# A change to a kernel

A Trainium2 kernel in raw Bass. Each change is traced through the code before it is run; then its result is given, and at the end why.

## The inputs

From the reference program:

~~~python
D_MODEL = 1024
BATCH = 1
SEQ = 256
DEPTH = 1
N_MEM = 256
D_LRU = D_MODEL // 2
LRU_BLOCKS = 8
LRU_BLOCK_DIM = D_LRU // LRU_BLOCKS
CONV_WIDTH = 4
LRU_C = 8.0
D_ATTN = D_MODEL - D_LRU
ATTN_HEADS = 8
ATTN_HEAD_DIM = D_ATTN // ATTN_HEADS
MOBA_BLOCK = 256
MOBA_TOPK = 3
MOBA_Q_CHUNK = 16
D_IN = 2 * D_LRU + 3 * D_ATTN
CROSS_HEADS = 4
CROSS_HEAD_DIM = D_MODEL // CROSS_HEADS
PEER_KEYS = 128
PEER_EXPERTS = PEER_KEYS * PEER_KEYS
PEER_HEADS = 8
PEER_TOPK = 16
PEER_QDIM = 256
PEER_HALF = PEER_QDIM // 2
PEER_TOKEN_CHUNK = 128
PEER_V_SCALE = 0.5
EPS = 1e-6
NEG = -1e30
kernel_name = "hymba_rglru_moba_peer_block"
_drawn_inputs = setup_inputs
def setup_inputs(seed: int = 0) -> dict:
    key = jax.random.key(seed)
    ks = jax.random.split(key, 32)
    def normal(k, shape, scale):
        return jax.random.normal(k, shape, jnp.float32) * scale
    def gain(k, shape):
        return 1.0 + normal(k, shape, 0.02)
    L = DEPTH
    u_a = jax.random.uniform(ks[8], (L, D_LRU), jnp.float32, minval=0.9, maxval=0.999)
    p_a = u_a ** (1.0 / LRU_C)
    lru_lambda = jnp.log(p_a) - jnp.log1p(-p_a)
    return {
        "x": normal(ks[0], (BATCH, SEQ, D_MODEL), 1.0),
        "mem": normal(ks[1], (BATCH, N_MEM, D_MODEL), 1.0),
        "ln_mix_g": gain(ks[2], (L, D_MODEL)),
        "w_in": normal(ks[3], (L, D_MODEL, D_IN), D_MODEL ** -0.5),
        "conv_w": normal(ks[4], (L, CONV_WIDTH, D_LRU), CONV_WIDTH ** -0.5),
        "conv_b": normal(ks[5], (L, D_LRU), 0.01),
        "lru_wa": normal(ks[6], (L, LRU_BLOCKS, LRU_BLOCK_DIM, LRU_BLOCK_DIM), LRU_BLOCK_DIM ** -0.5),
        "lru_ba": normal(ks[7], (L, D_LRU), 0.01),
        "lru_wx": normal(ks[9], (L, LRU_BLOCKS, LRU_BLOCK_DIM, LRU_BLOCK_DIM), LRU_BLOCK_DIM ** -0.5),
        "lru_bx": normal(ks[10], (L, D_LRU), 0.01),
        "lru_lambda": lru_lambda,
        "gn_lru_g": gain(ks[11], (L, D_LRU)),
        "gn_attn_g": gain(ks[12], (L, D_ATTN)),
        "w_out": normal(ks[13], (L, D_MODEL, D_MODEL), D_MODEL ** -0.5),
        "ln_cross_g": gain(ks[14], (L, D_MODEL)),
        "ln_mem_g": gain(ks[15], (L, D_MODEL)),
        "w_cq": normal(ks[16], (L, D_MODEL, D_MODEL), D_MODEL ** -0.5),
        "w_ck": normal(ks[17], (L, D_MODEL, D_MODEL), D_MODEL ** -0.5),
        "w_cv": normal(ks[18], (L, D_MODEL, D_MODEL), D_MODEL ** -0.5),
        "w_co": normal(ks[19], (L, D_MODEL, D_MODEL), D_MODEL ** -0.5),
        "ln_ffn_g": gain(ks[20], (L, D_MODEL)),
        "peer_wq": normal(ks[21], (L, D_MODEL, PEER_HEADS * PEER_QDIM), D_MODEL ** -0.5),
        "peer_subkeys": normal(ks[22], (L, PEER_HEADS, 2, PEER_KEYS, PEER_HALF), PEER_HALF ** -0.5),
        "peer_u": normal(ks[23], (L, PEER_EXPERTS, D_MODEL), D_MODEL ** -0.5),
        "peer_v": normal(ks[24], (L, PEER_EXPERTS, D_MODEL), PEER_V_SCALE),
        "ln_final_g": gain(ks[25], (D_MODEL,)),
    }
def setup_inputs(seed=0):
    import zlib
    import numpy as np
    out = dict(_drawn_inputs(seed))
    spreads = {}
    factors = {'lru_ba': 8.0,
     'lru_bx': 6.934,
     'gn_lru_g': 2.789,
     'ln_cross_g': 7.406,
     'ln_mem_g': 6.05,
     'ln_final_g': 7.841,
     'ln_ffn_g': 8.0}
    for name, (base, spread) in spreads.items():
        noise = np.random.default_rng([zlib.crc32(name.encode()), seed]).standard_normal(out[name].shape)
        drawn = base * np.exp(spread * noise) if base else spread * noise
        out[name] = __import__('jax').numpy.asarray(drawn.astype(out[name].dtype))
    for name, factor in factors.items():
        out[name] = (out[name] * factor).astype(out[name].dtype)
    return out
~~~

## The kernel

This version passes the check below. Parts that the changes do not touch are left out, as marked.

~~~python
from contextlib import ExitStack
import concourse.bass as bass
from concourse import mybir
F32 = mybir.dt.float32
F32R = mybir.dt.float32r
U32 = mybir.dt.uint32
ALU = mybir.AluOpType
ACT = mybir.ActivationFunctionType
X = mybir.AxisListType.X
XY = mybir.AxisListType.XY
ds = bass.ds
P = 128
T, D = 256, 1024
TT, DC = T // P, D // P
LC = 4
HEADS, DH = 8, 64
CHEADS, CDH = 4, 256
PH, TOPK, KEYS = 8, 16, 128
# ... lines 19 to 22 left out
WCOL = 256
# ... lines 24 to 30 left out
UNITS = ([("w_in", WCOL * i, "cols") for i in range(8)] + [("w_in", WCOL * i, "rows") for i in range(8, 10)]
         + [("w_ck", WCOL * i, "cols") for i in range(4)] + [("w_cv", WCOL * i, "rows") for i in range(3)]
         + [("w_out", WCOL * i, "groups") for i in range(4)] + [("w_cv", WCOL * 3, "rows")]
         + [("w_cq", WCOL * i, "cols") for i in range(4)] + [("w_co", WCOL * i, "rows") for i in range(4)]
         + [("w_pq", WCOL * i, "cols") for i in range(8)])
U_LRU, U_GATE, U_Q, U_K, U_V, U_CK, U_CV, U_OUT, U_CV3, U_CQ, U_CO, U_PQ = 0, 2, 4, 6, 8, 10, 14, 17, 21, 22, 26, 30
NU = len(UNITS)
WRAW = 4
POOL_LOW = (U_CQ, U_PQ)
# ... lines 40 to 53 stand in the diff
SETS = ((0, 0, 64, 8), (0, 64, 64, 8), (1, 0, 32, 4), (1, 32, 32, 4))
BATCHES = ((0, 0, 1), (0, 1, 3), (0, 3, 5), (0, 5, PH), (1, 0, 3), (1, 3, PH))
EARLY = 2
PARTS0 = 14
# ... lines 58 to 64 stand in the diff
        def at(name, off, shape, dt=F32):
            return nc.alloc_sbuf_tensor_at(name, [P] + shape, dt, offset=base + off)
        def sem(name):
# ... lines 68 to 76 stand in the diff
        xt = at("xt", 136 * K, [DC, 2, T], F32R)
        raw = at("raw", 152 * K, [2, 2, D])
        hl = at("hl", 168 * K, [2, 2, D], F32R)
        hl2 = at("hl2", 128 * K, [2, D], F32R)
        hl3v = at("hl3v", 136 * K, [2, D], F32R)
        xr2 = at("xr2", 144 * K, [TT, D])
        m = 184 * K
        ident = at("ident", m, [P]); m += 512
        iota = at("iota", m, [P]); m += 512
# ... lines 86 to 89 left out
        hl3u = at("hl3u", m, [2, D], F32R)
        whl2 = at("whl2", m, [4, 2, DT], F32R)
        m += 8 * K
        whl = at("whl", m, [4, 2, DT], F32R)
        mask = at("mask", m, [3 * P])
        krow = at("krow", m, [TT, 3, P])
        zeros = at("zeros", m + 4 * K, [512])
        oh_i = at("oh_i", m, [2, GRP, P])
# ... lines 98 to 109 stand in the diff
        candw = at("candw", m + K, [256])
        eq = at("eq", m, [2, TOPK, TOPK])
        rwork = at("rwork", m + 2 * K, [P])
        topv = at("topv", m + 2 * K + 512, [3, TOPK])
        topi = at("topi", m + 2 * K + 704, [3, TOPK], U32)
        posu = at("posu", m + 2 * K + 896, [2, TOPK], U32)
        dest = at("dest", m + 3 * K + 512, [PH * TOPK])
        m += 4 * K + 512
        gate = at("gate", m, [WT]); m += 768
        widx = at("widx", m, [WT], U32); m += 768
        tcol = at("tcol", m, [8]); m += 32
# ... lines 121 to 123 left out
        mr = at("mr", 64 * K, [TT, D])
# ... lines 125 to 128 left out
        keys = at("keys", 80 * K, [2 * PH, KEYS])
        xs = at("xs", 88 * K, [TT, D])
# ... lines 131 to 134 left out
        qpt = at("qpt", 96 * K, [2 * PH, T])
        kct = at("kct", 112 * K, [DC, T])
        bd = at("bd", 120 * K, [2, LC, P])
        vc = at("vc", 120 * K, [TT, D])
        srow = at("srow", 112 * K, [TT * PH, 2, KEYS])
# ... lines 140 to 146 left out
        acc = ctx.enter_context(nc.psum_tensor("acc", [P, 4, 512], F32))
        SS, RS = 0, 16
        ND = 32
        SP = 48
# ... lines 151 to 153 left out
        s_par, s_mem, s_bd, s_keys, s_xd, s_xr2, s_out = (sem(n) for n in (
            "s_par", "s_mem", "s_bd", "s_keys", "s_residual_stored", "s_residual_back", "s_out"))
        s_x = [sem(f"s_x{i}") for i in range(TT)]
        s_w0, s_w0h, s_w0l, s_warm, s_yc = (sem(n) for n in ("s_w0_first", "s_w0_first_high", "s_w0_first_low", "s_warm", "s_y_chunk"))
        s_wr = [sem(f"s_wraw{i}") for i in range(WRAW)]
        s_wh, s_wl, s_wlp, s_wmm, s_weva, s_wevd = (sem(n) for n in ("s_w_high", "s_w_low", "s_w_low_pool", "s_w_mm", "s_w_evac_act", "s_w_evac_dve"))
        s_const = sem("s_const")
        s_sq, s_var, s_std, s_t0, s_res, s_xs, s_tr, s_th, s_tl = (sem(n) for n in (
            "s_squares", "s_variance", "s_deviation", "s_tile0_mm", "s_residual", "s_scaled", "s_transposed", "s_t_high", "s_t_low"))
        s_rcp = sem("s_reciprocal")
        s_pool, s_dve = sem("s_pool_chain"), sem("s_dve_chain")
        s_spe, s_spc = sem("s_softplus_exp"), sem("s_softplus_done")
        s_cv, s_lg, s_sg, s_at, s_b2, s_sqr, s_y = (sem(n) for n in (
            "s_conv", "s_lru_gate_mm", "s_lru_sigmoid", "s_lru_a_tanh", "s_lru_1ma2", "s_lru_sqrt", "s_lru_y"))
        s_gss, s_gad, s_gmm, s_gh, s_gl = (sem(n) for n in ("s_group_squares", "s_group_adds", "s_group_sums", "s_group_high", "s_group_low"))
        s_sc, s_mx, s_ex, s_pn, s_pt, s_pe, s_pv, s_pve = (sem(n) for n in (
            "s_scores", "s_att_max", "s_att_exp", "s_att_probs", "s_att_transposed", "s_att_probs_t", "s_att_pv", "s_att_out"))
        s_cl = sem("s_cross_low")
        s_ks, s_ke, s_rt, s_ge, s_gr = (sem(n) for n in (
            "s_key_scores", "s_key_rows", "s_routed", "s_gate_exp", "s_gates"))
        s_zero = sem("s_zeroed")
        s_sca = [sem(f"s_scattered{i}") for i in range(len(SETS))]
        s_kt, s_kte = sem("s_key_cols_mm"), sem("s_key_cols")
        s_oi, s_ojq, s_oja, s_gm, s_gw, s_fx = (sem(n) for n in (
            "s_onehot_i", "s_sq_distance", "s_onehot_j", "s_route_mm", "s_route_placed", "s_late_gelu_used"))
        s_wb = [sem(f"s_wmap{i}") for i in range(2)]
        s_wbp = [sem(f"s_wmap_first{i}") for i in range(2)]
# ... lines 181 to 188 stand in the diff
        s_ya, s_fs, s_ss, s_fd, s_fin = (sem(n) for n in ("s_y_added", "s_fin_squares", "s_fin_sums", "s_fin_dev", "s_fin"))
        s_fg, s_frc, s_fb, s_outa = (sem(n) for n in ("s_fin_gain", "s_fin_reciprocal", "s_fin_broadcast", "s_out_act"))
        def pcol(name, c, n=1):
            o = PAR[name][0] + c
            return pars[:, o:o + n]
        def rows(ap):
# ... lines 195 to 214 left out
        def set_ranks(ap, k):
            o = PH * sum(nr for _, _, _, nr in SETS[:k])
            return ap[:, o:o + PH * SETS[k][3]].rearrange("p (h r) -> p h r", h=PH)
        def batch_key(b):
            t, h0, h1 = BATCHES[b]
            return part_key(4 * (PH * t + h1) - 1)
        def eslot(k, part, second):
            return (hl[:, 0], hl[:, 1], hl2, hl3v if second else hl3u)[k][:, part]
        wz = wmap.rearrange("(p a n) o -> p a (n o)", p=P, n=512)
        wm = wmap.rearrange("(i j t) o -> i j (t o)", i=KEYS, t=WT)
        def ubank(j):
            return bank[j % 4] if j < WEAVE else bank[j % 2]
        def group_token(g):
            return HT + OT - GRP * (g + 1)
        def wslots(p):
            return (whl if p % 4 < 2 else whl2)[:, 2 * (p % 2):2 * (p % 2) + 2]
        def fma_step(c):
            return FMA0 + c * (KEYS - 4 - FMA0) // NSD
# ... lines 233 to 238 stand in the diff
        @block.sync
        def _(sp):
            for t in range(TT):
                sp.dma_start(xr[:, t], x[P * t:P * t + P, :]).then_inc(s_x[t], 16)
            sp.dma_start(pars[:], par).then_inc(s_par, 16)
            sp.dma_start(wraw[:, 0, 0:4], wd["w_in"][:, 0:4, 0:WCOL]).then_inc(s_w0, 16)
            sp.dma_start(wraw[:, 0, 4:8], wd["w_in"][:, 4:8, 0:WCOL]).then_inc(s_wr[0], 16)
            def unit(u):
                name, c0, _ = UNITS[u]
                if u >= WRAW:
                    wsplit(sp, u - WRAW)
                sp.dma_start(wraw[:, u % WRAW], wd[name][:, :, c0:c0 + WCOL]).then_inc(s_wr[u % WRAW], 16)
            unit(1)
            sp.dma_start(mr[:], rows(mem)).then_inc(s_mem, 16)
            for u in range(2, WRAW):
                unit(u)
            sp.wait_ge(s_const, 11)
            for k, src in enumerate((wa, wx)):
                for half in range(2):
                    q = slice(64 * half, 64 * half + 64)
                    sp.dma_start(bd[q, k, :, q], src[half::2].rearrange("m d e -> d m e")).then_inc(s_bd, 16)
            for u in range(WRAW, NU):
                unit(u)
                if u % 2 == 0 and u // 2 - U_CK // 2 in range(NZERO):
                    z = (u - U_CK) // 2
                    n = KEYS * WT // 512 // NZERO
                    sp.dma_start(wz[:, z * n:z * n + n], zeros[:].unsqueeze(1).broadcast_to([P, n, 512])).then_inc(s_zero, 16)
                if u == U_CO + 1:
                    sp.dma_start(keys[:], keys_t).then_inc(s_keys, 16)
            sp.wait_ge(s_pv, 8 + 4)
            for k in range(4):
                sp.dma_start(raw[:, k // 2, k % 2], u_t[k // 2][:, k % 2]).then_inc(s_raw[k], 16)
            sp.wait_ge(s_res, 2 * TT)
            sp.dma_start(rows(xres), xr[:]).then_inc(s_xd, 16)
            ad = adump.rearrange("(i j t) o -> i j (t o)", i=KEYS, t=NS)
            def dump(j0, j1):
                sp.wait_ge(s_ua, j1)
                sp.dma_start(ad[:, j0:j1], act_s[:, j0:j1]).then_inc(s_ad, 16)
# ... lines 277 to 282 stand in the diff
                    dump(96, 120)
            for k in range(4):
                sp.wait_ge(s_ul, KEYS - 4 + k + 1)
                sp.dma_start(raw[:, k // 2, k % 2], vd[k // 2][:, k % 2]).then_inc(s_raw[k], 16)
            def weights(p):
                sp.wait_ge(s_A, p - 1)
                sp.dma_start(wblk[:, p % 2], wm[:, WBK * p:WBK * p + WBK]).then_inc(s_wb[p % 2], 16)
            sp.wait_ge(s_rt, TT * PH)
            for k, (_, _, _, nr) in enumerate(SETS):
                sp.wait_ge(s_sca[k], 16 * nr * PH)
# ... lines 293 to 295 left out
            sp.wait_ge(s_um, KEYS)
            sp.dma_start(xr2[:], rows(xres)).then_inc(s_xr2, 16)
            for j in range(4, KEYS):
                sp.wait_ge(s_vl, j - 3)
                sp.dma_start(raw[:, j // 2 % 2, j % 2], vd[j // 2][:, j % 2]).then_inc(s_raw[j % 4], 16)
                if j % 2 and (j + 3) // 2 < NWB:
                    weights((j + 3) // 2)
            for c in range(0, DC, 2):
                sp.wait_ge(s_fin, c + 1)
                sp.dma_start(out[P * c:P * c + P, :], fin[:, c]).then_inc(s_out, 16)
            sp.wait_ge(s_out, 16 * DC // 2)
            sp.wait_ge(s_outa, 16 * DC // 2)
        @block.gpsimd
        def _(pool):
            nc.gpsimd.memset(bd[:].rearrange("p a b c -> p (a b c)"), 0.0).then_inc(s_const, 1)
            nc.gpsimd.memset(zeros[:], 0.0).then_inc(s_const, 1)
# ... lines 312 to 314 left out
            nc.gpsimd.affine_select(out=ident[:], in_=ident[:], compare_op=ALU.not_equal, fill=1.0, base=0,
                                    pattern=[[-1, P]], channel_multiplier=1).then_inc(s_const, 1)
            nc.gpsimd.affine_select(out=mask[:, 0:P], in_=mask[:, 0:P], compare_op=ALU.is_ge, fill=NEG, base=0,
                                    pattern=[[-1, P]], channel_multiplier=1).then_inc(s_const, 1)
            nc.gpsimd.affine_select(out=mask[:, P:3 * P], in_=mask[:, P:3 * P], compare_op=ALU.is_ge, fill=NEG, base=P,
                                    pattern=[[-1, 2 * P]], channel_multiplier=1).then_inc(s_const, 1)
            nc.gpsimd.iota(iota[:], pattern=[[1, P]], base=0, channel_multiplier=0,
                           allow_small_or_imprecise_dtypes=True).then_inc(s_const, 1)
            nc.gpsimd.memset(ones[:], 1.0).then_inc(s_const, 1)
            for t in range(TT):
                nc.gpsimd.iota(tcol[:, t:t + 1], pattern=[[1, 1]], base=P * t, channel_multiplier=1,
                               allow_small_or_imprecise_dtypes=True).then_inc(s_const, 1)
            nc.gpsimd.memset(tcol[:, 3:4], EPS).then_inc(s_const, 1)
            nc.gpsimd.memset(cx[:, :, 0:CONV - 1], 0.0).then_inc(s_const, 1)
            def add(dst, src):
                return nc.gpsimd.tensor_tensor(dst, dst, src, ALU.add)
            pool.wait_ge(s_gss, 1)
            add(r_[:, 0], r_[:, 1]).then_inc(s_gad, 1)
            add(r_[:, 2], r_[:, 3]).then_inc(s_gad, 1)
            pool.wait_ge(s_gad, 2)
            add(r_[:, 0], r_[:, 2]).then_inc(s_gad, 1)
            for c in range(1, LC):
                pool.wait_ge(s_gss, 1 + c + 1)
                pool.wait_ge(s_gad, 2 + c)
                add(i_[:, 0], i_[:, c]).then_inc(s_gad, 1)
# ... lines 340 to 344 left out
            for b, (t, h0, h1) in enumerate(BATCHES):
                pool.wait_ge(s_gr, b + 1)
                for h in range(h0, h1):
                    for k in (2 * t, 2 * t + 1):
                        nr = SETS[k][3]
                        if h:
                            pool.wait_ge(s_sca[k], 16 * nr * h)
                        for r in range(nr):
                            nc.gpsimd.indirect_dma_start(
                                out=wmap, out_offset=bass.IndirectOffsetOnAxis(ap=set_ranks(widx, k)[:, h, r:r + 1], axis=0),
                                in_=set_ranks(gate, k)[:, h, r:r + 1], in_offset=None, compute_op=ALU.add).then_inc(s_sca[k], 16)
            for k, (_, _, _, nr) in enumerate(SETS):
                pool.wait_ge(s_sca[k], 16 * nr * PH)
# ... lines 358 to 367 stand in the diff
                                             in_offset=bass.IndirectOffsetOnAxis(ap=idx_v[:, c:c + 1], axis=0)).then_inc(s_vg[c % NVG], 16)
        @block.scalar
        def _(act):
            def w_high(u):
                act.wait_ge(s_wr[u % WRAW], 16 * (u // WRAW + 1))
                if u >= 2:
# ... lines 374 to 380 left out
            def take_out(u):
                act.wait_ge(s_wmm, u + 1)
                dst = unit_dst(u)
                for k in range(2):
                    last = nc.scalar.activation(dst(k), acc[:, 2 * (u % 2) + k, 0:WCOL], ACT.Copy)
# ... lines 386 to 392 left out
            def squares(n, t, src, junk):
                nc.scalar.activation(junk[:, t], src[:, t], ACT.Square,
                                     accum_out=stat[:, SS + 2 * n + t:SS + 2 * n + t + 1]).then_inc(s_sq, 1)
            def split0(c0, c1):
                return nc.scalar.activation(wsp[:, 0, 0, c0:c1], wraw[:, 0, c0:c1], ACT.Copy)
            def t_high(k, gain, dst):
                for c in range(DC):
                    if c % 2 == 0:
                        act.wait_ge(s_tr, 4 * k + c // 2 + 1)
                    nc.scalar.activation(dst[:, c, 0], bank[c // 2][:, T * (c % 2):T * (c % 2) + T], ACT.Copy,
                                         scale=pcol(gain, c)).then_inc(s_th, 1)
            def unit_dst(u):
                def cols(dst, u0):
                    return lambda k: dst[:, 2 * (u - u0) + k]
                def token_rows(dst, u0):
                    return lambda k: dst[:, k, WCOL * (u - u0):WCOL * (u - u0) + WCOL]
                if u < U_GATE:
                    return lambda k: cx[:, 2 * u + k, CONV - 1:]
                for u1, f, dst, u0 in ((U_Q, cols, gel, U_GATE), (U_K, cols, qt, U_Q), (U_V, cols, ktt, U_K),
                                       (U_CK, token_rows, v_sb, U_V), (U_CV, cols, kct, U_CK), (U_OUT, token_rows, vc, U_CV), (U_CQ, token_rows, vc, U_CV3 - 3),
                                       (U_CO, cols, qct, U_CQ), (NU, cols, qpt, U_PQ)):
                    if u < u1:
                        return f(dst, u0)
# ... lines 416 to 432 left out
            act.wait_ge(s_const, 11)
# ... lines 434 to 462 left out
            def group_high(c):
                src, gain = (a_, "gn_lru") if c < LC else (ya, "gn_attn")
                nc.scalar.activation(mixt[:, c, 0], src[:, c % LC], ACT.Copy, scale=pcol(gain, c % LC)).then_inc(s_gh, 1)
# ... lines 466 to 564 left out
            def gate_exp(b):
                t, h0, h1 = BATCHES[b]
                act.wait_ge(s_rt, PH * t + h1)
# ... lines 568 to 575 left out
            def gelu(j):
# ... lines 577 to 579 left out
                if n:
                    if j >= ROUTE0 + 2:
                        act.wait_ge(s_fx, j - ROUTE0 - 1)
                    nc.scalar.activation(late[:, j % 2, 0:n], ubank(j)[:, DT - n:DT], ACT.Gelu)
                nc.scalar.activation(act_s[:, j], ubank(j)[:, DT:T], ACT.Gelu).then_inc(s_ua, 1)
            def onehots_j(g):
                t0, slot = group_token(g) - HT, g % 2
# ... lines 587 to 611 left out
            def a_high(p):
                act.wait_ge(s_A, p + 1)
                nc.scalar.activation(wslots(p)[:, :, 0], act_w[:, 2 * p:2 * p + 2], ACT.Copy).then_inc(s_Wh, 1)
            exps = EARLY
            for j in range(KEYS):
# ... lines 617 to 625 left out
                if j == WEAVE:
                    act.wait_ge(s_kt, 1)
                    nc.scalar.activation(kt3[:], bank[2][:, 0:3 * P].rearrange("p (a t) -> p a t", a=3)[:, :, HT:HT + OT], ACT.Copy).then_inc(s_kte, 1)
# ... lines 629 to 631 left out
                if j == KEYS - 3:
                    act.wait_ge(s_gw, NGRP)
# ... lines 634 to 638 left out
            act.wait_ge(s_fx, KEYS - ROUTE0)
# ... lines 640 to 645 left out
            for c in range(DC):
                act.wait_ge(s_al, c + 1)
                nc.scalar.activation(fin[:, c], vbank(c)[:, DT:T + DT], ACT.Copy).then_inc(s_ysp, 1)
# ... lines 649 to 653 left out
            nc.scalar.activation(fin_dev, acc[:, 0, 0:TT], ACT.Sqrt, bias=tcol[:, 3:4], scale=1.0 / D).then_inc(s_fd, 1)
# ... lines 655 to 658 left out
        def _(dve):
            V = nc.vector
            chain = [0]
            def link(ins):
                chain[0] += 1
                ins.then_inc(s_dve, 1)
                dve.wait_ge(s_dve, chain[0])
# ... lines 666 to 671 left out
            def tile_norm(n, t, src, dst):
                dve.wait_ge(s_sq, TT * n + t + 1 if n < 2 else 2 * TT + 5 * (n - 2) + 3 + t + 1)
                ss = stat[:, SS + 2 * n + t:SS + 2 * n + t + 1]
                if n >= 2:
                    link(V.tensor_reduce(ss, stat[:, QS + 4 * t:QS + 4 * t + 4], X, ALU.add))
                V.tensor_scalar(ss, ss, 1.0 / D, EPS, ALU.mult, ALU.add).then_inc(s_var, 1)
# ... lines 678 to 681 left out
                else:
                    link(V.reciprocal(rd, rd))
                    V.tensor_scalar(dst[:, t], src[:, t], rd, None, ALU.mult).then_inc(s_xs, 1)
            def t_low(k, gain, dst):
                for c in range(DC):
                    dve.wait_ge(s_th, DC * k + c + 2 - c % 2)
                    V.scalar_tensor_tensor(dst[:, c, 1], bank[c // 2][:, T * (c % 2):T * (c % 2) + T], pcol(gain, c),
                                           dst[:, c, 0].bitcast(F32), ALU.mult, ALU.subtract).then_inc(s_tl, 1)
# ... lines 690 to 695 left out
            V.scalar_tensor_tensor(c4(0), lam, -1.0, lam, ALU.mult, ALU.max).then_inc(s_spe, 1)
            def split0(c0, c1):
                return V.tensor_tensor(wsp[:, 0, 1, c0:c1], wraw[:, 0, c0:c1], wsp[:, 0, 0, c0:c1].bitcast(F32), ALU.subtract)
# ... lines 699 to 707 left out
            unit(1)
            for s in range(1, CONV):
                dve.wait_ge(s_cv, LC * s)
                for mch in range(LC):
                    V.scalar_tensor_tensor(cv_[:, mch], cx[:, mch, s:s + T], pcol("conv_w", LC * s + mch), cv_[:, mch],
                                           ALU.mult, ALU.add).then_inc(s_cv, 1)
# ... lines 714 to 719 stand in the diff
            link(V.reciprocal(z, z))
            link(V.tensor_tensor(z, z, e, ALU.mult))
            link(V.tensor_tensor(z2, z, z, ALU.mult))
            link(V.tensor_scalar(q, z2, 1.0 / 17, None, ALU.mult))
            for n in (15, 13, 11, 9, 7, 5, 3):
                link(V.scalar_tensor_tensor(q, q, 1.0 / n, z2, ALU.add, ALU.mult))
            link(V.scalar_tensor_tensor(q, q, 1.0, z, ALU.add, ALU.mult))
            link(V.tensor_scalar(z, lam, -1.0, 0.0, ALU.mult, ALU.max))
            link(V.scalar_tensor_tensor(sp8, q, 2.0, z, ALU.mult, ALU.add))
            V.tensor_scalar(sp8, sp8, -8.0, None, ALU.mult).then_inc(s_spc, 1)
# ... lines 730 to 733 left out
            link(V.tensor_tensor(i_[:], i_[:], cv_[:], ALU.mult))
            unit(6)
            dve.wait_ge(s_at, 1)
            link(V.tensor_tensor(r_[:], a_[:], a_[:], ALU.mult))
            V.scalar_tensor_tensor(th_[:], r_[:], 1.0, th_[:], ALU.add, ALU.mult).then_inc(s_b2, 1)
            unit(7)
            def normalise(n, widths):
# ... lines 741 to 743 left out
                link(V.reciprocal(stat[:, st + 4:st + 6], stat[:, st + 2:st + 4]))
                o = 0
                for t, wdt in enumerate(widths):
                    last = V.tensor_scalar(pbuf[:, slot, o:o + wdt], pbuf[:, slot, o:o + wdt], stat[:, st + 4 + t:st + 5 + t],
                                           None, ALU.mult)
                    o += wdt
                last.then_inc(s_pn, 1)
            def masked_max(h):
# ... lines 752 to 755 left out
                link(V.scalar_tensor_tensor(pbuf[:, slot, 0:3 * P], bank[SCB + slot][:, 0:3 * P], DH ** -0.5, mask[:],
                                            ALU.mult, ALU.add))
# ... lines 758 to 760 left out
            def head_out(h):
                half = slice(64 * (h % 2), 64 * (h % 2) + 64)
# ... lines 763 to 766 left out
            link(V.tensor_tensor(i_[:], i_[:], th_[:], ALU.mult))
# ... lines 768 to 770 left out
            for mch in range(LC):
                last = V.tensor_tensor_scan(r_[:, mch], a_[:, mch], i_[:, mch], 0.0, ALU.mult, ALU.add)
            link(last)
            dve.wait_ge(s_at, 2)
            normalise(1, (P, 2 * P))
            V.tensor_tensor(a_[:], r_[:], gel[:], ALU.mult).then_inc(s_y, 1)
            def group_low(c):
                src, gain = (a_, "gn_lru") if c < LC else (ya, "gn_attn")
                dve.wait_ge(s_gh, c + 1)
                V.scalar_tensor_tensor(mixt[:, c, 1], src[:, c % LC], pcol(gain, c % LC), mixt[:, c, 0].bitcast(F32),
                                       ALU.mult, ALU.subtract).then_inc(s_gl, 1)
# ... lines 782 to 801 left out
            V.tensor_scalar(stat[:, SS + 12:SS + 16], bank[OUB][:, T:T + 4], 1.0 / 512, EPS, ALU.mult, ALU.add).then_inc(s_var, 1)
# ... lines 803 to 805 left out
            def out_residual(u, t):
                c0 = WCOL * (u - U_OUT)
# ... lines 808 to 814 left out
            def cross_residual(u, t):
                c0 = WCOL * (u - U_CO)
# ... lines 817 to 834 left out
            def cross_max(h):
# ... lines 836 to 838 left out
                link(V.tensor_reduce(stat[:, st:st + 2], bank[SCB + n % 2][:].rearrange("p (t k) -> p t k", t=TT), X, ALU.max))
                dve.wait_ge(s_pt, n - 1)
                V.tensor_scalar(stat[:, st:st + 2], stat[:, st:st + 2], -CDH ** -0.5, None, ALU.mult).then_inc(s_mx, 1)
# ... lines 842 to 865 left out
            def split_low_halves(k, ready, have):
                dve.wait_ge(*have)
                for n in range(2):
                    q = slice(512 * n, 512 * n + 512)
# ... lines 870 to 872 left out
            def best16(src, work, k):
                link(V.max(topv[:, k, 0:8], src))
                link(V.match_replace(work, topv[:, k, 0:8], src, LOWEST))
                link(V.max(topv[:, k, 8:16], work))
                V.max_index(topi[:, k, 0:8], topv[:, k, 0:8], src)
                link(V.max_index(topi[:, k, 8:16], topv[:, k, 8:16], work))
            def route_part(n, part):
                t, h = n // PH, n % PH
                if part < 2:
                    if part == 0 and t == 0:
                        dve.wait_ge(s_ke, h + 1)
                    best16(srow[:, PH * t + h, part], rwork[:], part)
                elif part == 2:
                    link(V.tensor_tensor(cand[:].rearrange("p (a b) -> p a b", a=TOPK),
                                         topv[:, 0].unsqueeze(2).broadcast_to([P, TOPK, TOPK]),
                                         topv[:, 1].unsqueeze(1).broadcast_to([P, TOPK, TOPK]), ALU.add))
                    best16(cand[:], candw[:], 2)
                else:
                    V.tensor_scalar(posu[:, 0], topi[:, 2], 4, None, ALU.logical_shift_right)
                    link(V.tensor_scalar(posu[:, 1], topi[:, 2], 15, None, ALU.bitwise_and))
                    link(V.tensor_tensor(eq[:].rearrange("p a k b -> p (a k) b"),
                                         flat(posu[:]).unsqueeze(2).broadcast_to([P, 2 * TOPK, TOPK]),
                                         iota[:, 0:TOPK].unsqueeze(1).broadcast_to([P, 2 * TOPK, TOPK]), ALU.is_equal))
                    link(V.tensor_tensor(eq[:], eq[:], topi[:, 0:2].unsqueeze(2).broadcast_to([P, 2, TOPK, TOPK]), ALU.mult))
# ... lines 897 to 908 stand in the diff
                last_batch = b == len(BATCHES) - 1
# ... lines 910 to 916 stand in the diff
                to = dest[:, ks].rearrange("p (h k) -> p h k", k=TOPK)
                gs = stat[:, GS:GS + n]
                link(V.tensor_reduce(gs, ex, X, ALU.add))
# ... lines 920 to 927 stand in the diff
                        p, src, rs = slice(nt * r, nt * r + nt), slice(t0, t0 + nt), slice(nr * r, nr * r + nr)
                        V.tensor_copy(set_ranks(gate, k)[p, h0:h1], ex[src, :, rs])
                        last = V.tensor_copy(set_ranks(widx, k)[p, h0:h1], to[src, :, rs])
                last.then_inc(s_gr, 1)
            def onehots_i(g):
                t0, slot = group_token(g) - HT, g % 2
                if g >= 2:
                    dve.wait_ge(s_gm, g - 1)
                for k in range(GRP):
                    c = t0 + k
                    last = V.tensor_scalar(oh_i[:, slot, k], iota[:], kt3[:, 0, c:c + 1], kt3[:, 2, c:c + 1],
                                           ALU.is_equal, ALU.mult)
                last.then_inc(s_oi, 1)
            def place(g):
                dve.wait_ge(s_gm, g + 1)
                j0, c = ROUTE0 + 2 * g, P + group_token(g)
                dve.wait_ge(s_ua, j0)
                w = bank[2 + g % 2][:].rearrange("p (t j) -> p j t", t=GRP)
                aw = act_w[:, :, c:c + GRP]
                V.tensor_copy(aw[:, j0:KEYS], w[:, j0:KEYS])
                V.tensor_tensor(aw[:, 0:j0], w[:, 0:j0], aw[:, 0:j0], ALU.mult).then_inc(s_gw, 1)
            def late_gelu(j):
                n = placed(j)
                dve.wait_ge(s_gw, n // GRP)
                dve.wait_ge(s_ua, j + 1)
                V.tensor_tensor(act_w[:, j, DT - n:DT], act_w[:, j, DT - n:DT], late[:, j % 2, 0:n], ALU.mult).then_inc(s_fx, 1)
# ... lines 954 to 964 stand in the diff
                    gates(0)
                    route_parts(4, 5)
                else:
                    p0 = 2 * (u - U_PQ) - (u > U_PQ + 2)
                    route_parts(p0, p0 + 2)
# ... lines 970 to 976 left out
            def a_low(p):
                dve.wait_ge(s_Wh, p + 1)
                V.tensor_tensor(wslots(p)[:, :, 1], act_w[:, 2 * p:2 * p + 2], wslots(p)[:, :, 0].bitcast(F32), ALU.subtract).then_inc(s_Wl, 1)
            def weigh(p):
                if p < 2:
                    dve.wait_ge(s_wbp[p], 16)
                else:
                    dve.wait_ge(s_wb[p % 2], 16 * (p // 2))
# ... lines 985 to 1001 stand in the diff
                    split_low_halves(j % 4, s_ul, (s_uh, j + 5))
                elif j < KEYS - 4:
                    split_low(j % 4, s_ul, (s_uh, j + 5))
                elif j < KEYS - 1:
                    split_low(j % 4, s_vl, (s_vh, j + 5 - KEYS), second=True)
# ... lines 1007 to 1009 left out
                if parts < 4 * TT * PH and j == part_key(parts):
                    route_part(parts // 4, parts % 4)
                    parts += 1
                if j in range(ROUTE0, ROUTE0 + 2 * NGRP, 2):
                    place((j - ROUTE0) // 2)
                if placed(j):
# ... lines 1016 to 1021 stand in the diff
                    for p in range(2):
                        weigh(p)
                if j == KEYS - 3:
                    for p in range(2):
                        a_low(p)
# ... lines 1027 to 1032 left out
            for j in range(KEYS - 4):
# ... lines 1034 to 1038 left out
                if c < NSD and j == fma_step(c):
                    sparse_fma(c)
                    c += 1
            for c in range(DC):
                dve.wait_ge(s_ysp, c + 1)
                dve.wait_ge(s_yc, c + 1)
                V.tensor_tensor(fin[:, c, NS:T], vbank(c)[:, 0:DT], fin[:, c, NS:T], ALU.add).then_inc(s_ya, 1)
# ... lines 1046 to 1049 left out
            for c in range(DC):
                V.tensor_tensor(fin[:, c], fin[:, c], acc[:, 1, 0:T], ALU.mult).then_inc(s_fin, 1)
        @block.tensor
        def _(pe):
            def transposes(n, src, busy=0, u=0):
                for t in range(TT):
# ... lines 1056 to 1059 left out
                    for c in range(DC):
                        o = T * (c % 2) + P * t
                        last = pe.transpose(bank[c // 2][:, o:o + P], src[:, t, P * c:P * c + P], ident[:])
                        if t == 1 and c % 2:
                            last.then_inc(s_tr, 1)
            def unit(u, xin, fresh=None, part=(0, DC)):
# ... lines 1066 to 1071 left out
                kind = UNITS[u][2]
                wh, wl = wsp[:, u % 2, 0], wsp[:, u % 2, 1]
                for k in range(2):
                    q = slice(P * k, P * k + P)
                    groups = ((0, LC), (LC, DC)) if kind == "groups" else ((0, DC),)
                    for g, (c0, c1) in enumerate(groups):
                        dst = acc[:, 2 * (u % 2) + k, WCOL * g:WCOL * g + WCOL]
                        for c in range(max(c0, part[0]), min(c1, part[1])):
# ... lines 1080 to 1119 left out
            pe.wait_ge(s_const, 2)
            keep_busy(10, acc[:, 3], zeros[:, 0:P])
            pe.wait_ge(s_const, 11)
# ... lines 1123 to 1266 left out
            for j in range(WEAVE, KEYS):
# ... lines 1268 to 1270 left out
                if j == WEAVE:
                    pe.wait_ge(s_gr, len(BATCHES))
                    pe.wait_ge(s_ua, WEAVE)
                    for k in range(3):
                        last = pe.transpose(bank[2][:, P * k:P * k + P], krow[:, 1, k], ident[:])
                    last.then_inc(s_kt, 1)
                if j in range(ROUTE0, ROUTE0 + 2 * NGRP, 2):
                    route((j - ROUTE0) // 2)
            def v_key(k, first=False, final=False):
                vh, vl = eslot(k % 4, 0, True), eslot(k % 4, 1, True)
                whole = (whl if k % 8 < 4 else whl2)[:, k % 4]
                for c in range(DC):
                    if first and c == 4:
                        pe.wait_ge(s_ua, KEYS)
                        pe.wait_ge(s_gw, NGRP)
                    q = slice(P * c, P * c + P)
                    both = vbank(c).rearrange("p (a t) -> p a t", a=2)[:, :, 0:DT]
                    pe.matmul(both, vh[:, q], whole, start=first, stop=False, skip_group_check=True)
                    last = pe.matmul(both[:, 0], vl[:, q], whole[:, 0], start=False, stop=False, skip_group_check=True)
                    if final:
                        last.then_inc(s_al, 1)
                return last
            def v_chunk(k, c):
                vh, vl = eslot(k % 4, 0, True), eslot(k % 4, 1, True)
                ah, al = whl2[:, k % 4, 0], whl2[:, k % 4, 1]
                q = slice(P * c, P * c + P)
                for a, b in ((ah, vh), (al, vh), (ah, vl)):
                    last = pe.matmul(vbank(c)[:, 0:DT], b[:, q], a, start=False, stop=False, skip_group_check=True)
                return last
            def square_sum(c):
                pe.wait_ge(s_fs, c + 1)
                for t in range(TT):
                    last = pe.matmul(acc[:, 0, t:t + 1], ysq[:, c, P * t:P * t + P], ones[:, 0:1], start=c == 0 and t == 0,
                                     stop=c == DC - 1, skip_group_check=True)
                return last
            def seed():
                pe.wait_ge(s_xr2, 16)
                for c in range(DC):
                    for t in range(TT):
                        pe.matmul(vbank(c)[:, P * t:P * t + P], xr2[:, t, P * c:P * c + P], ident[:], start=False, stop=False,
                                  skip_group_check=True)
# ... lines 1312 to 1319 stand in the diff
                v_key(j, first=j == 0).then_inc(s_vm, 1)
            seed()
            with pe.Fori(1, KEYS // 8 - 1) as it:
                for k in range(8):
                    pe.wait_ge(s_vl, it * 8 + (k + 1))
                    pe.wait_ge(s_Wl, it * 4 + (k // 2 + 1))
# ... lines 1326 to 1345 left out
            for t in range(TT):
                last = pe.matmul(acc[:, 1, P * t:P * t + P], fin_rec[:, t:t + 1].broadcast_to([P, P]), ident[:],
                                 start=True, stop=True, skip_group_check=True)
            last.then_inc(s_fb, 1)
def kernel(**inputs):
# ... lines 1351 to 1356 left out
    par = np.concatenate([
        chunks(i["ln_mix_g"][0], DC), chunks(i["ln_mem_g"][0], DC), chunks(i["ln_cross_g"][0], DC), chunks(i["ln_ffn_g"][0], DC),
        chunks(i["gn_lru_g"][0], LC), chunks(i["gn_attn_g"][0], LC), chunks(i["ln_final_g"], DC), chunks(i["conv_w"][0], LC), chunks(i["conv_b"][0], LC),
        chunks(i["lru_ba"][0], LC), chunks(i["lru_bx"][0], LC), chunks(i["lru_lambda"][0], LC)], axis=1)
    u_t = i["peer_u"][0].reshape(KEYS, KEYS // 2, 2, DC, P).transpose(1, 4, 2, 3, 0).reshape(KEYS // 2, P, 2, D)
    keys_t = i["peer_subkeys"][0].reshape(2 * PH, KEYS, P).transpose(2, 0, 1)
    arrays = {
        "x": i["x"][0], "mem": i["mem"][0], "par": par, "wa": i["lru_wa"][0], "wx": i["lru_wx"][0],
        "w_in": i["w_in"][0], "w_ck": i["w_ck"][0], "w_cv": i["w_cv"][0], "w_out": i["w_out"][0], "w_cq": i["w_cq"][0],
        "w_co": i["w_co"][0], "w_pq": i["peer_wq"][0], "keys_t": keys_t, "u_t": u_t, "v": i["peer_v"][0],
    }
    arrays = {k: np.ascontiguousarray(a) for k, a in arrays.items()}
    nc = bacc.Bacc("TRN2", target_bir_lowering=False, num_devices=1)
# ... lines 1370 to 1378 stand in the diff
~~~

## The check

Each version is built for the chip and then run in the instruction-level simulator with its race detector on. The run must end, and the outputs must be finite and agree with the reference within bounds. A version can fail by a data race, a semaphore race, a deadlock, NaN or inf, wrong values, a read of memory that it has not written, or a refusal by the build. The simulator fills memory that was never written with NaN and refuses most reads of bytes that still belong to an earlier tile. The race detector takes semaphore waits and drains, with what follows from them, as order. Queue order serves between TensorE's matmuls and transposes, except in the row-tile case below; on another engine it does not order a compute instruction's write after an earlier compute instruction's read, whatever the distance. It also counts as data races, when nothing orders them, two engines on one PSUM bank and 32-partition quadrant, reads included; two matmuls from different row tiles of one tiling mode into one bank and quadrant; and two Pool instructions in which different Q7 cores both read or both write the same 16 partitions, the cores being counted from each operand's start partition. A wait on an engine's compute instruction covers its earlier compute instructions. Most reads of SBUF or PSUM bytes last written under another tensor's name are refused, padding included.

## Change 1, to the kernel above

~~~diff
--- before.py
+++ after.py
@@ -40,14 +40,17 @@
 ACT_SCALED = ((2, 1), (3, 0))
 DVE_EVAC = set(range(U_OUT, U_CV3)) | set(range(U_CO, U_PQ))
 GRP = 4
-NS = 32
+NS, NSA = 40, 32
+NSB = NS - NSA
 DT = T - NS
-HT = P - 2 * NS
-OT = 32
+HT = 64
+OT = P - HT - NS
 NGRP = OT // GRP
 WT = P + HT
-NSD = NS * PH * TOPK // P
-FMA0, NVG = 34, 3
+NDA, NDB = NSA * PH * TOPK // P, NSB * PH * TOPK // P
+NSD = NDA + NDB
+ACTB = 8
+FMA0, NVG = 10, 3
 NZERO = 6
 WBK = 2
 NWB = KEYS // WBK
@@ -58,7 +61,7 @@
 HALVES = 0
 WEAVE = 92
 ROUTE0 = 95
-def build(nc, x, mem, par, wa, wx, w, keys_t, u_t, v, wmap, adump, xres, out):
+def build(nc, x, mem, par, wa, wx, w, keys_t, u_t, v, wmap, adump, sgate, sidx, xres, out):
     ctx = ExitStack()
     with ctx:
         base = 16512
@@ -68,9 +71,9 @@
             return ctx.enter_context(nc.semaphore(name))
         K = 1024
         act_s = at("act_s", 0, [KEYS, NS])
-        act_w = at("act_w", 16 * K, [KEYS, DT])
+        act_w = at("act_w", 20 * K, [KEYS, DT])
         vg = at("vg", 0, [NVG, D])
-        acc_s = at("acc_s", 12 * K, [D])
+        acc_s = at("acc_s", 12 * K, [2, D])
         fin = at("fin", 16 * K, [DC, T])
         ysq = at("ysq", 24 * K, [DC, T])
         xr = at("xr", 128 * K, [TT, D])
@@ -98,12 +101,14 @@
         oh_j = at("oh_j", m + 4 * K, [2, GRP, P])
         m += 8 * K
         kt3 = at("kt3", m, [3, OT])
-        gate_s = at("gate_s", m + 384, [NSD])
-        idx_v = at("idx_v", m + 512, [NSD], U32)
-        idx_a = at("idx_a", m + 640, [NSD], U32)
+        gate_s = at("gate_s", m + 288, [NSD])
+        idx_v = at("idx_v", m + 448, [NSD], U32)
+        idx_a = at("idx_a", m + 608, [NSD], U32)
         late = at("late", m + 768, [2, OT])
-        aw_s = at("aw_s", m + 1024, [NSD])
-        w_s = at("w_s", m + 1152, [NSD])
+        aw_s = at("aw_s", m + 960, [NSD])
+        w_s = at("w_s", m + 1120, [NSD])
+        stage_g = at("stage_g", m + 1280, [PH * TOPK])
+        stage_i = at("stage_i", m + 1792, [PH * TOPK], U32)
         sel = at("sel", m + 4352, [NS])
         wblk = at("wblk", m + 1280, [2, WBK, WT])
         cand = at("cand", m, [256])
@@ -181,8 +186,10 @@
         s_A = sem("s_weighed")
         s_raw = [sem(f"s_raw{i}") for i in range(4)]
         s_uh, s_ul, s_um, s_ua = (sem(n) for n in ("s_u_high", "s_u_low", "s_u_mm", "s_u_gelu"))
-        s_ad, s_ag, s_ws, s_fma, s_al = (sem(n) for n in (
-            "s_act_dumped", "s_act_gathered", "s_sparse_weights", "s_sparse_fma", "s_al_sums"))
+        s_ad, s_ws, s_fma, s_al = (sem(n) for n in ("s_act_dumped", "s_sparse_weights", "s_sparse_fma", "s_al_sums"))
+        s_stg, s_sst, s_sbk, s_ix = (sem(n) for n in (
+            "s_sparse_staged", "s_sparse_stored", "s_sparse_back", "s_sparse_index"))
+        s_ag = [sem(f"s_act_gathered{i}") for i in range(-(-NSD // ACTB))]
         s_vg = [sem(f"s_v_rows{i}") for i in range(NVG)]
         s_ysp = sem("s_y_sparse")
         s_vh, s_vl, s_Wh, s_Wl, s_vm = (sem(n) for n in ("s_v_high", "s_v_low", "s_a_high", "s_a_low", "s_v_mm"))
@@ -233,6 +240,7 @@
         fin_dev, fin_rec = stat[:, 106:106 + TT], stat[:, 108:108 + TT]
         def vbank(c):
             return acc[:, c] if c < 4 else bank[c - 4]
+        SPARSE = ((P - NS, NSA, 0, NDA), (P - NSB, NSB, NDA, NDB))
         def placed(j):
             return GRP * max(0, min(NGRP, (j - ROUTE0) // 2 + 1))
         block = ctx.enter_context(nc.Block())
@@ -277,6 +285,18 @@
             for j in range(4, KEYS):
                 sp.wait_ge(s_ul, j - 3)
                 sp.dma_start(raw[:, j // 2 % 2, j % 2], u_t[j // 2][:, j % 2]).then_inc(s_raw[j % 4], 16)
+                if j == 88:
+                    sp.wait_ge(s_stg, 1)
+                    for far, near in ((sgate, stage_g), (sidx, stage_i)):
+                        for t0, nt, c0, nc_ in SPARSE:
+                            sp.dma_start(far[P * c0:P * (c0 + nc_), :].rearrange("(r t c) o -> t r (c o)", t=nt, c=nc_),
+                                         near[t0:t0 + nt, :].rearrange("t (r c) -> t r c", c=nc_)).then_inc(s_sst, 16)
+                if j == 96:
+                    sp.wait_ge(s_sst, 64)
+                    for far, near in ((sgate, gate_s), (sidx, idx_v)):
+                        for t0, nt, c0, nc_ in SPARSE:
+                            sp.dma_start(near[:, c0:c0 + nc_],
+                                         far[P * c0:P * (c0 + nc_), :].rearrange("(p c) o -> p (c o)", p=P)).then_inc(s_sbk, 16)
                 if j in (40, 72, 104):
                     dump(j - 40, j - 8)
                 if j == 126:
@@ -358,10 +378,15 @@
             for p in range(2):
                 nc.gpsimd.dma_start(wblk[:, p], wm[:, WBK * p:WBK * p + WBK]).then_inc(s_wbp[p], 16)
             pool.wait_ge(s_ad, 16 * 5)
+            pool.wait_ge(s_ix, 1)
+            def act_rows(c0, c1):
+                for c in range(c0, min(c1, NSD)):
+                    nc.gpsimd.indirect_dma_start(out=aw_s[:, c:c + 1], out_offset=None, in_=adump,
+                                                 in_offset=bass.IndirectOffsetOnAxis(ap=idx_a[:, c:c + 1], axis=0)).then_inc(s_ag[c // ACTB], 16)
+            act_rows(0, ACTB)
             for c in range(NSD):
-                nc.gpsimd.indirect_dma_start(out=aw_s[:, c:c + 1], out_offset=None, in_=adump,
-                                             in_offset=bass.IndirectOffsetOnAxis(ap=idx_a[:, c:c + 1], axis=0)).then_inc(s_ag, 16)
-            for c in range(NSD):
+                if c >= NVG:
+                    act_rows(ACTB + 4 * (c - NVG), ACTB + 4 * (c - NVG + 1))
                 if c >= NVG:
                     pool.wait_ge(s_fma, c - NVG + 1)
                 nc.gpsimd.indirect_dma_start(out=vg[:, c % NVG], out_offset=None, in_=v,
@@ -714,6 +739,15 @@
             t_low(1, "ln_mem", memt)
             unit(2)
             unit(3)
+            dve.wait_ge(s_const, 11)
+            link(V.tensor_copy(posu[:, 0, 0:1], tcol[:, 0:1]))
+            V.tensor_scalar(posu[:, 1, 0:1], posu[:, 0, 0:1], NSA - 1, None, ALU.bitwise_and)
+            link(V.tensor_scalar(posu[:, 1, 1:2], posu[:, 0, 0:1], NSB - 1, None, ALU.bitwise_and))
+            V.tensor_copy(tcol[:, 2:3], posu[:, 1, 0:1])
+            link(V.tensor_copy(tcol[:, 4:5], posu[:, 1, 1:2]))
+            V.tensor_scalar(tcol[:, 5:6], tcol[:, 4:5], float(NSA), None, ALU.add)
+            V.tensor_scalar(sel[:, 0:NSA], iota[:, 0:NSA], tcol[:, 2:3], None, ALU.is_equal)
+            V.tensor_scalar(sel[:, NSA:NS], iota[:, 0:NSB], tcol[:, 4:5], None, ALU.is_equal)
             dve.wait_ge(s_spc, 1)
             e, z, z2, q, sp8 = c4(1), c4(2), c4(3), c4(4), c4(5)
             link(V.tensor_scalar(z, e, 2.0, None, ALU.add))
@@ -897,12 +931,6 @@
                     ks = slice(TOPK * h, TOPK * h + TOPK)
                     link(V.tensor_reduce(krow[:, t, 0:2, ks], eq[:], X, ALU.add))
                     V.tensor_scalar(krow[:, t, 2, ks], topv[:, 2], topv[:, 2, 0:1], None, ALU.subtract).then_inc(s_rt, 1)
-            def sparse_rows(dst, src):
-                nr = NSD // PH
-                to, fr = (a.rearrange("p (h k) -> p h k", h=PH) for a in (dst[:], src[:]))
-                for r in range(TOPK // nr):
-                    last = V.tensor_copy(to[NS * r:NS * r + NS], fr[P - NS:P, :, nr * r:nr * r + nr])
-                link(last)
             def gates(b):
                 t, h0, h1 = BATCHES[b]
                 n, ks = h1 - h0, slice(TOPK * h0, TOPK * h1)
@@ -910,7 +938,7 @@
                 kd = slice(0, TOPK * PH) if last_batch else ks
                 link(V.scalar_tensor_tensor(dest[:, kd], krow[:, t, 0, kd], float(KEYS), krow[:, t, 1, kd], ALU.mult, ALU.add))
                 if last_batch:
-                    sparse_rows(idx_v, dest)
+                    link(V.tensor_copy(stage_i[:], dest[:]))
                 link(V.tensor_scalar(dest[:, ks], dest[:, ks], float(WT), tcol[:, t:t + 1], ALU.mult, ALU.add))
                 dve.wait_ge(s_ge, b + 1)
                 ex = krow[:, t, 2, ks].rearrange("p (h k) -> p h k", k=TOPK)
@@ -920,8 +948,7 @@
                 link(V.reciprocal(gs, gs))
                 link(V.tensor_tensor(ex, ex, gs.unsqueeze(2).broadcast_to([P, n, TOPK]), ALU.mult))
                 if last_batch:
-                    sparse_rows(gate_s, krow[:, t, 2])
-                    link(V.tensor_scalar(idx_a[:], idx_v[:], float(NS), tcol[:, 2:3], ALU.mult, ALU.add))
+                    V.tensor_copy(stage_g[:], krow[:, t, 2]).then_inc(s_stg, 1)
                 for k in (2 * t, 2 * t + 1):
                     _, t0, nt, nr = SETS[k]
                     for r in range(TOPK // nr):
@@ -954,11 +981,6 @@
             def route_parts(p0, p1):
                 for p in range(p0, p1):
                     route_part(p // 4, p % 4)
-            for r in range(P // NS):
-                q = slice(NS * r, NS * r + NS)
-                last = V.tensor_scalar(tcol[q, 2:3], tcol[q, 0:1], float(-NS * r), None, ALU.add)
-            link(last)
-            V.tensor_scalar(sel[:], iota[:, 0:NS], tcol[:, 2:3], None, ALU.is_equal)
             for u in range(U_PQ, NU - 2):
                 unit(u)
                 if u == U_PQ + 2:
@@ -985,17 +1007,18 @@
                 aw = act_w[:, 2 * p:2 * p + 2, 0:WT]
                 V.tensor_tensor(aw, aw, wblk[:, p % 2], ALU.mult).then_inc(s_A, 1)
             def sparse_fma(c):
-                if c == 0:
-                    dve.wait_ge(s_ag, 16 * NSD)
-                    V.tensor_tensor(w_s[:], gate_s[:], aw_s[:], ALU.mult).then_inc(s_ws, 1)
-                    dve.wait_ge(s_ws, 1)
+                if c % ACTB == 0:
+                    cs = slice(c, min(c + ACTB, NSD))
+                    dve.wait_ge(s_ag[c // ACTB], 16 * (cs.stop - cs.start))
+                    V.tensor_tensor(w_s[:, cs], gate_s[:, cs], aw_s[:, cs], ALU.mult).then_inc(s_ws, 1)
+                    dve.wait_ge(s_ws, c // ACTB + 1)
                 dve.wait_ge(s_vg[c % NVG], 16 * (c // NVG + 1))
-                w = w_s[:, c:c + 1]
-                if c:
+                w, to = w_s[:, c:c + 1], acc_s[:, c // NDA]
+                if c % NDA:
                     dve.wait_ge(s_fma, c)
-                    V.scalar_tensor_tensor(acc_s[:], vg[:, c % NVG], w, acc_s[:], ALU.mult, ALU.add).then_inc(s_fma, 1)
+                    V.scalar_tensor_tensor(to, vg[:, c % NVG], w, to, ALU.mult, ALU.add).then_inc(s_fma, 1)
                 else:
-                    V.tensor_scalar(acc_s[:], vg[:, 0], w, None, ALU.mult).then_inc(s_fma, 1)
+                    V.tensor_scalar(to, vg[:, c % NVG], w, None, ALU.mult).then_inc(s_fma, 1)
             parts, batches = PARTS0, EARLY
             for j in range(KEYS):
                 if HALVES <= j < KEYS - 4:
@@ -1016,6 +1039,12 @@
                     late_gelu(j)
                 if j == ROUTE0 - 2:
                     dve.wait_ge(s_kte, 1)
+                if j == ROUTE0 + 2 * NGRP:
+                    dve.wait_ge(s_sbk, 64)
+                    for (_, _, c0, nc_), col in zip(SPARSE, (2, 5)):
+                        cs = slice(c0, c0 + nc_)
+                        last = V.tensor_scalar(idx_a[:, cs], idx_v[:, cs], float(NS), tcol[:, col:col + 1], ALU.mult, ALU.add)
+                    last.then_inc(s_ix, 1)
                 if j + 2 in range(ROUTE0, ROUTE0 + 2 * NGRP, 2):
                     onehots_i((j + 2 - ROUTE0) // 2)
                 if j == KEYS - 4:
@@ -1312,8 +1341,9 @@
             def sparse_sums():
                 pe.wait_ge(s_fma, NSD)
                 for c in range(DC):
-                    pe.matmul(vbank(c)[:, DT:T], acc_s[:, P * c:P * c + P], sel[:], start=False, stop=False,
-                                     skip_group_check=True)
+                    for k, q in enumerate((slice(0, NSA), slice(NSA, NS))):
+                        pe.matmul(vbank(c)[:, DT + q.start:DT + q.stop], acc_s[:, k, P * c:P * c + P], sel[:, q], start=False,
+                                  stop=False, skip_group_check=True)
             for j in range(8):
                 pe.wait_ge(s_vl, j + 1)
                 pe.wait_ge(s_Wl, j // 2 + 1)
@@ -1370,9 +1400,11 @@
     ap = {k: nc.dram_tensor(k, a.shape, mybir.dt.from_np(a.dtype), kind="ExternalInput").ap() for k, a in arrays.items()}
     wmap = nc.dram_tensor("wmap", (KEYS * KEYS * WT, 1), F32, kind="Internal").ap()
     adump = nc.dram_tensor("adump", (KEYS * KEYS * NS, 1), F32, kind="Internal").ap()
+    sgate = nc.dram_tensor("sgate", (P * NSD, 1), F32, kind="Internal").ap()
+    sidx = nc.dram_tensor("sidx", (P * NSD, 1), U32, kind="Internal").ap()
     xres = nc.dram_tensor("xres", (T, D), F32, kind="Internal").ap()
     out = nc.dram_tensor("out", (D, T), F32, kind="ExternalOutput").ap()
     w = {k: ap[k] for k in ("w_in", "w_ck", "w_cv", "w_out", "w_cq", "w_co", "w_pq")}
-    build(nc, ap["x"], ap["mem"], ap["par"], ap["wa"], ap["wx"], w, ap["keys_t"], ap["u_t"], ap["v"], wmap, adump, xres, out)
+    build(nc, ap["x"], ap["mem"], ap["par"], ap["wa"], ap["wx"], w, ap["keys_t"], ap["u_t"], ap["v"], wmap, adump, sgate, sidx, xres, out)
     r = run(nc, [arrays], core_ids=[0])
     return np.roll(r.results[0]["out"].reshape(D, T), -NS, axis=1).T.reshape(1, T, D)
~~~

### Trace

1. The hunks in order.
- Constants: NS 40, NSA 32, NSB 8, DT 216, HT 64, OT 24, NGRP 6, WT 192, NDA 32, NDB 8, NSD 40, ACTB 8, FMA0 10.
- `build` takes the DRAM tensors `sgate` and `sidx`.
- `act_w` moves to 20K and `acc_s` becomes [2, D].
- The small tiles at `m` move, and `stage_g` and `stage_i` are new.
- Semaphores: `s_stg`, `s_sst`, `s_sbk`, `s_ix` and the list `s_ag`.
- `SPARSE` is new.
- SP stores the staged rows at j 88 and loads them back at j 96.
- Pool interleaves the activation gathers with the row gathers.
- DVE builds `tcol` 2, 4, 5 and `sel` early.
- `sparse_rows` is removed. `gates` fills the stages.
- The old `tcol`/`sel` code is removed.
- `sparse_fma` works in batches. `idx_a` is computed at j 107.
- PE sums two halves. The host adds the two DRAM tensors.

2. Large SBUF tiles. `act_s` is 128·40·4 = 20480 B, so it ends at 20K. `act_w` is 128·216·4 = 110592 B = 108K, so it ends at 128K, where `xr` and `hl2` begin. `vg` covers 0..12K and `acc_s` 12K..20K. `fin` starts at 16K, so `acc_s[:, 1]` lies under `fin[:, 0:4]`. Can `fin` be written while PE still reads `acc_s`? ACT writes `fin[:, c]` after `act.wait_ge(s_al, c + 1)`, from columns DT..T+DT = 216..472 of the bank. These include the sparse columns 216..255, so the result needs `sparse_sums` before the final key. Its call site is left out. With that order, a wait on the later matmul covers the earlier ones.

3. Does `acc_s[:, 1]` overwrite live `act_s`? It is first written at c = 32. The gathers behind `s_ag` follow `pool.wait_ge(s_ad, 16 * 5)`, so every dump has finished. Closed. For `srow` at 112K, key 109 spans 114656..115520 and crosses 114688. With the old base it spanned 114048..114944 and crossed it as well. Routing has finished before `place(0)` writes that far, because PE waits for `s_gr` 6 at WEAVE. `qpt` at 96K is now reached by key 90 instead of key 91. Its readers are in left-out lines.

4. Small tiles, as offsets from `m`:
- `kt3` 0..288
- `gate_s` 288..448
- `idx_v` 448..608
- `idx_a` 608..768
- `late` 768..960
- `aw_s` 960..1120
- `w_s` 1120..1280
- `stage_g` 1280..1792
- `stage_i` 1792..2304
- `wblk` 1280..4352 (2·2·192·4 = 3072 B)
- `sel` 4352..4512, inside the 4608 B

The stages lie over `candw`, `eq`, `rwork` and `wblk`.

5. Stages against the routing scratch. `link(V.tensor_copy(stage_i[:], dest[:]))` follows linked instructions. The last readers of `candw` and `rwork` are linked `V.max` calls, and the last reader of `eq` is a linked `tensor_reduce`. Each link waits for its own completion, so the old reads are over. Closed.

6. Index mapping. Part A has tokens 88..119, `r` = 4, c = 32, and partition 32r+t. Part B has tokens 120..127, `r` = 16, c = 8, and partition 8r+t. Loading `(p c)` gives that partition order. `tcol` 2 is p&31, `tcol` 4 is p&7, and `tcol` 5 is p&7 + 32. `idx_a = idx·40 + position` matches `adump` as (i j t). `sel` compares with the same values. The SBUF side steps partitions in dim 0 only, as the Trainium skill requires of a DMA. Four stores give 64 and four loads give 64. Values are right.

7. Early DVE block. `posu[:, 0]` is linked before its use. The unlinked `bitwise_and` is followed by a linked one, which covers it. The same holds for `tcol` 2, then 4. `iota` and `tcol` 0 come from Pool behind `s_const` 11. Closed.

8. SP at j = 88: `sp.wait_ge(s_stg, 1)` stands after the load of key 88. DVE at iteration j splits key j+4, so without key 89 it gets through iteration 84 and stops in 85. Does `gates(5)` run by iteration 84? That turns on `batch_key(5) = part_key(63)`, and `part_key` is left out. A deadlock is possible here, but the printed lines do not decide it.

9. Stages against `wblk`. SP issues stores that read `stage_g` and `stage_i`, with completion on `s_sst`. Pool writes these bytes with `nc.gpsimd.dma_start(wblk[:, p], ...)`. `wblk[:, 0]` spans 1280..2816 and covers both stages. Which wait puts the write after the reads? Pool's waits from its scatter loop up to it are `pool.wait_ge(s_gr, b + 1)` up to 6 and the `s_sca` waits.
- `s_gr` 6 comes from DVE after `s_stg`. That shows the stages were filled, not that they were stored.
- `s_sca` is raised only by Pool's own scatters.
- `s_sst` is waited on only by SP at j = 96. It is a new name, so no unchanged left-out line can wait on it.
- `s_ad`, which SP's later dumps raise, is waited on after the two `wblk` loads.

The Trainium skill's DMA page says only the completion semaphore orders one DMA after another, since nothing orders work across the 16 engines. The SP reads and the Pool write are therefore unordered. The scatters take long, but elapsed time is not order to the detector. This is a data race on SBUF.

10. The way back. Loads into `gate_s` and `idx_v` overwrite old `cand`/`eq` bytes. SP waited for `s_stg`, which covers DVE's earlier reads. The DRAM write-then-read is covered by `s_sst` 64. DVE waits for `s_sbk` 64 before `idx_a`, and Pool waits for `s_ix` before using `idx_v`. Closed.

11. Gathers and FMAs. NSD 40 gives five `s_ag` semaphores of eight gathers, 128 each. `act_rows(0, 8)` comes first. At c = 3 rows 8..11 follow and at c = 4 rows 12..15, which needs only `s_fma` 2, so `sparse_fma(8)` can be fed. Rows 36..39 go out at c = 10. `fma_step(39)` = 10 + 39·114//40 = 121, below 124. `c // NDA` is 0 to 31 and then 1. No cycle arises.

12. Routing groups. `group_token(0)` = 84 and `group_token(5)` = 64. `c = P + 84` = 212, and `DT - 4` = 212, so `late` agrees with `place`. The last group is placed at j 105, and `idx_a` comes at 107. PE's halves write columns 216..247 and 248..255 with `start=False`, over the residual seed, as intended.

13. Weighing. The arithmetic and index changes hold together. The fault the printed lines establish on every schedule is step 9: `wblk` is loaded over `stage_g` and `stage_i` with nothing ordering it after SP's stores. The deadlock of step 8 would come earlier, but it depends on a left-out function. The forecast is that the race detector reports a data race between the staged reads and the first `wblk` load.

Verdict before the run: it fails with a data race (chance of passing: 10 in 100).

### Result

The version failed with a data race.

~~~text
RaceCondition: Single-core race (core 0)
WRITE(wblk_85) without proper synchronization with prior op READ(stage_g_82) that updates s_sparse_stored to 16, but this WRITE only waited on s_sparse_stored >= 0. Both are SDMA packets (numbered per (queue, engine) ring, over the whole run, in the order their producers registered them): prior is packets on HWDGE queue of SP (qSPDynamicHW) engines 0,1,2,3,4,5,6,7,8,9,10,11,12,13,14,15 (#146 on engine 0); current is packets on SWDGE queue 0 (qPoolDynamic) engines 0,1,2,3,4,5,6,7,8,9,10,11,12,13,14,15 (#192 on engine 0): different DMA queues, and nothing but a waited semaphore orders packets ac [cut]
Prior Instruction I-391 :  SP DMACopy wait:S[s_sparse_staged]>=1 out=[dt.float32@sgate_set:[[32, 32], [1024, 4], [1, 32]]] in=[dt.float32@stage_g_82_set+11264:[[128, 32], [32, 4], [1, 32]]] queue=qSPDynamicHW mode=Copy oob_is_err=True cce_op=AluOpType.bypass single_packet=False ant_dge_precooked=True  update:S[s_sparse_stored]+=16
Current Instruction I-1536 :  PL DMACopy wait:S[s_scattered3]>=512 out=[dt.float32@wblk_85_set:[[768, 128], [1, 384]]] in=[dt.float32@wmap_set:[[24576, 128], [1, 384]]] queue=qPoolDynamic mode=Copy oob_is_err=True cce_op=AluOpType.bypass single_packet=False ant_dge_precooked=False  update:S[s_wmap_first0]+=16
~~~

## Trying a fix

Step 9 found it: I-1536, Pool's first load into `wblk_85`, waits on `s_scattered3` but has `s_sparse_stored >= 0` against I-391, SP's read of `stage_g_82`. Pool needs all four stores, 64, before either `wblk` load; the stages keep their bytes.

~~~diff
--- before.py
+++ after.py
@@ -376,4 +376,5 @@
             for k, (_, _, _, nr) in enumerate(SETS):
                 pool.wait_ge(s_sca[k], 16 * nr * PH)
+            pool.wait_ge(s_sst, 64)
             for p in range(2):
                 nc.gpsimd.dma_start(wblk[:, p], wm[:, WBK * p:WBK * p + WBK]).then_inc(s_wbp[p], 16)
~~~

Four stores add 16 each, so 64 means that every read of both stages has ended. SP issues them after `s_stg`, which DVE raises before `s_gr` 6, and no store waits for Pool, so no cycle arises. The failing run already got past key 88, which speaks against the deadlock of step 8. What remains is a later fault hidden by this one: the early `sel`, the left-out readers of `qpt`, or `fin` over `acc_s[:, 1]`. These look less likely than a pass. Chance of passing: 83 in 100.

The patched version passed the check.

The run confirms that 64 on `s_sst` orders the loads after the stores and that no deadlock or hidden fault follows; the patched version was not run on a chip. The patch cures the fault and gives up only overlap with the stores. "before either `wblk` load" asks too much: `wblk[:, 1]` starts at 2816, past the stages' end at 2304. Issued first, that load could go ahead of the wait.

## Why change 1 failed

The deciding rule is that only a waited completion semaphore orders DMAs on different queues; the Trainium skill's DMA page gives it. Before the change these bytes held only DVE's routing scratch, so `s_gr` was enough. The stages are the first tiles there that a DMA reads.

A chip has the same hazard: a late store could send map weights to `sgate` or `sidx` as gates or expert indices (not run). The long scatter chain may hide it but does not order it.

The trace in hindsight. The forecast was right, and step 9 decided it.

Step 5 is false where it says the last readers of `candw` and `rwork` "are linked `V.max` calls". In `best16` the last reader of `work` is `link(V.max_index(topi[:, k, 8:16], topv[:, k, 8:16], work))`. It is linked too, so the conclusion holds.

Step 11 is false in "needs only `s_fma` 2". At c = 4 `act_rows` is issued before that trip's wait, so rows 12 to 15 need only `s_fma` 1.

Step 2 leaned on the left-out call site of `sparse_sums`, and step 8 on the left-out `part_key`. The patched version, which keeps those lines, settles both doubts: no deadlock and no early `fin` write. Step 3 left the readers of `qpt` open in the same way, and the pass closes that too.

To carry over. When a new staging tile shares bytes with a tile that a later DMA loads, check that the load is ordered after the completion semaphore of the DMAs that read the staging tile, by a wait of its own issuing engine or through an engine that has waited. The semaphore of the engine that filled the tile is not enough, and neither is a shared queue when the bytes that both DMAs touch may go through different engines in the two.
